# A change to a kernel

A Trainium2 kernel in raw Bass. Each change is traced through the code before it is run; then its result is given, and at the end why.

## The inputs

From the reference program:

~~~python
D_MODEL = 1024
BATCH = 1
SEQ = 128
DEPTH = 2
DEC_BATCH = 1
DEC_SEQ = 512
PAST_LEN = 128
GRID_W = 64
N_ATT_LAYERS = (DEPTH + 1) // 2
N_SSD_LAYERS = DEPTH // 2
EPS = 1e-6
MIX_W = D_MODEL
DA_HEADS = 4
DA_HD = 64
DA_QK_W = DA_HEADS * 2 * DA_HD
DA_V_W = DA_HEADS * 2 * DA_HD
POOL_W = MIX_W - DA_V_W
POOL_WINDOWS = (2, 4, 8, 16)
POOL_GROUPS = 4
POOL_GC = POOL_W // POOL_GROUPS
ATT_IN_W = 2 * DA_QK_W + DA_V_W + POOL_W
Q_BLOCK = 128
ROPE_THETA = 10000.0
ROPE_NF = DA_HD // 4
SSD_DI = 2 * D_MODEL
SSD_HEADDIM = 64
SSD_HEADS = SSD_DI // SSD_HEADDIM
SSD_GROUPS = 4
SSD_STATE = 128
SSD_CONV = 3
SSD_CHUNK = 128
SSD_XBC_W = SSD_DI + 2 * SSD_GROUPS * SSD_STATE
SSD_IN_W = SSD_DI + SSD_XBC_W + 2 * SSD_HEADS
D_FF = 2816
FFN_CONV = 3
kernel_name = "hybrid_diffusion_diffattn_pool_ssd_step"
~~~

The reference program's inputs, by name, type and shape:

~~~text
x_prompt: float32 [1, 128, 1024]
x_sample: float32 [1, 512, 1024]
cache_k: float32 [1, 1, 128, 4, 2, 64]
cache_v: float32 [1, 1, 128, 4, 128]
state_ssm_fwd: float32 [1, 1, 32, 64, 128]
state_ssm_bwd: float32 [1, 1, 32, 64, 128]
c: float32 [1, 1024]
c_ctx: float32 [1024]
ada_w: float32 [2, 1024, 6144]
ada_b: float32 [2, 6144]
norm_mix_g: float32 [2, 1024]
norm_ffn_g: float32 [2, 1024]
att_w_in: float32 [1, 1024, 2048]
att_lambda: float32 [1, 4, 64]
att_subln_g: float32 [1, 128]
pool_w: float32 [1, 4, 128, 128]
pool_scale: float32 [1, 512]
att_w_out: float32 [1, 1024, 1024]
ssd_w_in: float32 [1, 1024, 5184]
ssd_conv_w: float32 [1, 3, 3072]
ssd_conv_b: float32 [1, 3072]
ssd_dt_bias: float32 [1, 2, 32]
ssd_a_log: float32 [1, 2, 32]
ssd_d: float32 [1, 32]
ssd_norm_g: float32 [1, 2048]
ssd_w_out: float32 [1, 2048, 1024]
ffn_w_up: float32 [2, 1024, 5632]
ffn_conv_w: float32 [2, 3, 5632]
ffn_conv_b: float32 [2, 5632]
ffn_w_down: float32 [2, 2816, 1024]
final_norm_g: float32 [1024]
~~~

## The kernel

This version passes the check below. Parts that the changes do not touch are left out, as marked.

~~~python
import math
from contextlib import ExitStack
import numpy as np
import concourse.bass as bass
from concourse import mybir
F32 = mybir.dt.float32
F32R = mybir.dt.float32r
ALU = mybir.AluOpType
ACT = mybir.ActivationFunctionType
AXX = mybir.AxisListType.X
P = 128
D = 1024
# ... lines 13 to 19 left out
CHUNKS = 1 + NS // P
# ... lines 21 to 27 left out
GROUPS = 4
GH = 8
# ... lines 30 to 50 left out
PARAM_AT = {}
# ... lines 52 to 59 left out
    after = {}
# ... lines 61 to 65 left out
        for kind in ("rotq", "rotk", "trk"):
# ... lines 67 to 81 left out
    after[(15, 3)] = after.get((15, 3), []) + [("out", 0), ("out", 1)] + after.pop((16, 0)) + [("out", 2), ("pool", 3)]
# ... lines 83 to 94 left out
    for ev in schedule:
        if ev[0] in readers:
# ... lines 97 to 103 left out
def ssd_schedule():
    after = {}
# ... lines 106 to 110 left out
    for g in range(GROUPS):
# ... lines 112 to 120 left out
        for c in range(CHUNKS):
# ... lines 122 to 127 left out
            put(*slots[at - (0 if (g, c) == (GROUPS - 1, 1) else 2)], "seg", g, c)
            put(*slots[at + 2], "yd", g, c)
        put(*slots[10], "stT", g)
        if g == GROUPS - 1:
            for i, ks in ((6, (0, 1, 2, 3)), (10, (4, 5, 6)), (13, (7, 8, 9)), (16, (10, 11))):
                for k in ks:
                    put(*slots[i], "ynorm", g, k)
            for k, i in enumerate((9, 10, 11, 11, 13, 14, 14, 16, 17, 17, 19, 20)):
                put(*slots[i], "yout", g, k)
# ... lines 137 to 157 left out
class Steps:
    def __init__(self, eng, sem):
        self.eng, self.sem, self.n, self.off = eng, sem, 0, 0
# ... lines 161 to 163 left out
    def wait(self):
        self.eng.wait_ge(self.sem, self.off + self.n)
# ... lines 166 to 170 left out
def bc(ap, at, n):
    shape = list(ap.shape)
    return ap.unsqueeze(at).broadcast_to(shape[:at] + [n] + shape[at:])
def build(nc, A, O):
    with ExitStack() as ctx:
# ... lines 176 to 292 left out
        R = a("R", [P, 2, GH, P])
# ... lines 294 to 300 left out
        dt, acs, dec, wst, eacs = (a(n, [P, CHUNKS, 64]) for n in ("dt", "acs", "dec", "wst", "eacs"))
# ... lines 302 to 304 left out
        cbm = a("cbm", [P, 2, P])
# ... lines 306 to 313 left out
        R_mid = at("R_mid", [P, 2, GH, P], F32, aligned(g_at + 12 * W * 4))[0]
        R_last = at("R_last", [P, 2, GH, P], F32, aligned(h_at + 12 * W * 4))[0]
        N_MID, N_ALL = CHUNKS * (GROUPS - 1), CHUNKS * GROUPS
        def row_home(n):
            if n < N_MID:
                return (R, R_mid)[n % 2]
            return (R, R_last)[(n - N_MID) % 2]
        def row_before(n):
            return n - 1 if n == N_MID else n - 2
        def rows_in(n, d_):
            if n < N_MID:
                return (R_in, RM_in)[n % 2][d_], 16 * (n // 2 + 1)
            i = n - N_MID
            return (RL_in[d_], 16 * (i // 2 + 1)) if i % 2 else (R_in[d_], 16 * (-(-N_MID // 2) + i // 2 + 1))
# ... lines 328 to 356 left out
        def bank(b, n=512, o=0):
            return ps[:, 512 * b + o:512 * b + o + n]
        def sem(name):
            return ctx.enter_context(nc.semaphore(name))
# ... lines 361 to 382 left out
        memset_done = sem("memset_done")
        xt_ps = sem("xt_ps")
        xt_done = sem("xt_done")
        wdt_hi_done = sem("wdt_hi_done")
        lam_e = sem("lam_e")
        abc_done = sem("abc_done")
        lam_s = sem("lam_s")
        sv_moved = sem("sv_moved")
        ada_mm = sem("ada_mm")
        ada_rows = sem("ada_rows")
        ada_cols = sem("ada_cols")
        mod_done = sem("mod_done")
        sq_added = sem("sq_added")
        y_added = sem("y_added")
        sq_ready = sem("sq_ready")
        ss_done = sem("ss_done")
        ms_done = sem("ms_done")
        root_done = sem("root_done")
        diag_done = sem("diag_done")
        rb_done = sem("rb_done")
        t_done = sem("t_done")
        gain_done = sem("gain_done")
        shift_hi = sem("shift_hi")
        shift_lo = sem("shift_lo")
        raw_ready = sem("raw_ready")
        ffn_v = sem("ffn_v")
        h_hi_done = sem("h_hi_done")
        h_ready = sem("h_ready")
        att_mm = sem("att_mm")
        att_free_act = sem("att_free_act")
        att_free_dve = sem("att_free_dve")
        q_roped = sem("q_roped")
        k_roped = sem("k_roped")
        smax = sem("smax")
        att_a = sem("att_a")
        o_sqd = sem("o_sqd")
        o_root = sem("o_root")
        o_dg = sem("o_dg")
        o_hi = sem("o_hi")
        pool_y = sem("pool_y")
        pool_hi = sem("pool_hi")
        g_ready = sem("mix_ready")
        ffn_id = sem("ffn_id")
        ffn_silu = sem("ffn_silu")
        hm_done = sem("hm_done")
        ffn_hi = sem("ffn_hi")
        f_ready = sem("ffn_ready")
        dtT_mm = sem("dtT_mm")
        dtT_copied = sem("dtT_copied")
        dt_xb = sem("dt_xb")
        dt_exp = sem("dt_exp")
        da_done = sem("da_done")
        acs_done = sem("acs_done")
        tot_w = sem("tot_w")
        acs_exp = sem("acs_exp")
        ssd_mm = sem("ssd_mm")
        ssd_free_act = sem("ssd_free_act")
        ssd_free_dve = sem("ssd_free_dve")
        conv_id = sem("conv_id")
        conv_silu = sem("conv_silu")
# ... lines 443 to 448 stand in the diff
        y_ready = sem("y_ready")
        y_sqd = sem("y_sqd")
        y_ss = sem("y_ss")
        yr_ms = sem("yr_ms")
        yr_root = sem("yr_root")
        yr_dg = sem("yr_dg")
        yr_rb = sem("yr_rb")
        rbs_done = sem("rbs_done")
        fin_ps = sem("fin_ps")
        fin_y = sem("fin_y")
        so_x = sem("so_x")
        da_read = sem("da_read")
        pmat_in = sem("pmat_in")
        y_stored = [sem("y_stored0"), sem("y_stored1")]
        block = ctx.enter_context(nc.Block())
        def pcol(name, i=0):
            return par[:, PARAM_AT[name] + i:PARAM_AT[name] + i + 1]
        def modc(layer, j, k, s):
            i = layer * 48 + j * 8 + k
            return mod[:, i, s:s + 1]
        def h_done(n, k):
            return h_ready, 8 * n + k + 1
        def rrow(n):
            return rbs if n else rrow_att
        def sums(n):
            return sums0[:, :] if n == 0 else sums_[:, :]
        def acc_free(a_):
            ends = acc_ends[a_]
            return (acc_free_act if ends[0] == "act" else acc_free_dve), ends[1]
        acc_ends, count = [], {"act": 0, "dve": 0}
        for a_ in range(A_F1 + FFN_TILES):
            who = "dve"
            if A_E <= a_ < A_O and (a_ - A_E) % 10 >= 6:
                who = "act"
            count[who] += 1
            acc_ends.append((who, count[who]))
        def dve_accs(a_):
            assert acc_ends[a_][0] == "dve"
            return acc_ends[a_][1]
        def y_squares(k):
            return y_sums[:, :] if k == 0 else (y_sq if k < 12 else y_sq_end)[k % 2][:, 0:W]
        def att_end(key):
            who, n = ATT_END[ATT_USE[key]]
            return (att_free_act if who == "act" else att_free_dve), n
        def ssd_end(key):
            who, n = SSD_END[SSD_USE[key]]
            return (ssd_free_act if who == "act" else ssd_free_dve), n
        def att_col(t):
            return (t % 3) * 512 + (t // 3) * P if t < 12 else 1536 + (t - 12) * P
        def ssd_tile(e):
            g, i = divmod(e, 10)
            return ("b", 16 + g) if i == 0 else ("c", 20 + g) if i == 1 else ("x", 4 * g + i - 2) if i < 6 else \
                ("z", 4 * g + i - 6)
        def ssd_col(e):
            kind, m = ssd_tile(e)
            return m * P if kind == "z" else DI + m * P
        kp = "(k p) m -> p k m"
        w_att = A["att_w_in"][0].rearrange(kp, p=P)
        w_ao = A["att_w_out"][0].rearrange(kp, p=P)
        w_ssd = A["ssd_w_in"][0].rearrange(kp, p=P)
# ... lines 509 to 524 left out
        def _(sp):
# ... lines 526 to 673 left out
            def row_loads(n, d_):
                g, c = divmod(n, CHUNKS)
                if n == N_MID + 1:
# ... lines 677 to 679 left out
                src = scr_acs[c, 32 * d_ + g * GH:32 * d_ + (g + 1) * GH, :]
                sp.dma_start(row_home(n)[:, d_, :, :], src.partition_broadcast(P)).then_inc(rows_in(n, d_)[0], 16)
            def state_loads(g):
                if g:
                    sp.wait_ge(ssd_mm, SSD_USE[("init", g - 1, 1)] + 1)
                for d_, name in enumerate(("state_ssm_fwd", "state_ssm_bwd")):
                    src = A[name][0, 0, g * GH:(g + 1) * GH].rearrange("(q r) p n -> (r p) q n", r=2)
                    sp.dma_start(st_in[:, d_, :, :], src).then_inc(st_in_dma, 16)
            def state_stores(g):
                for d_, name in enumerate(("new_state_fwd", "new_state_bwd")):
                    dst = O[name][0, 0, g * GH:(g + 1) * GH].rearrange("(q r) p n -> (r p) q n", r=2)
                    sp.wait_ge(*ssd_end(("stT", g, d_)))
                    sp.dma_start(dst, st_out[:, :, :]).then_inc(st_stored, 16)
            def beside(tile):
                for ev in SSD:
                    if SSD_TILE[ev] != tile:
                        continue
                    if ev[0] == "init" and ev[2] == 1 and ev[1] + 1 < GROUPS:
                        state_loads(ev[1] + 1)
                    if ev[0] == "yd":
                        n = CHUNKS * ev[1] + ev[2]
                        after = () if n == N_MID - 2 else (n + 1, n + 2) if n in (N_MID - 1, N_MID) else (n + 2,)
                        for i in after if n != N_MID - 1 else (n + 1,):
# ... lines 703 to 748 left out
        def _(pool):
            nc.gpsimd.memset(ones[:, :], 1.0).then_inc(ones_done, 1)
            def split(j, t, i, k):
# ... lines 752 to 762 left out
                for n_, (a_, b_) in enumerate(cuts):
                    pool.wait_ge(w_hi_done, 2 * t + (1 + n_))
                    ins = nc.gpsimd.tensor_tensor(w_lo[j % 2][:, a_:b_, :], raw[j][:, a_:b_, :],
                                                  w_hi[j % 2][:, a_:b_, :].bitcast(F32), ALU.subtract)
# ... lines 767 to 779 left out
        def _(pe):
# ... lines 781 to 889 left out
            for ev in ATT:
                kind = ev[0]
                if kind == "mm":
# ... lines 893 to 907 left out
                    continue
                if kind == "mix":
                    continue
                if kind == "out":
                    out_first(OUT_FIRST[2 * ev[1]:2 * ev[1] + 2])
                    continue
                if kind == "S":
# ... lines 915 to 929 left out
                    continue
                b = att_begin(ev)
                if kind == "ada":
                    ada_steps((8 + 2 * ev[1], 9 + 2 * ev[1]), b).then_inc(att_mm, 1)
                    continue
                if kind == "turn":
                    ada_turn(ev[1], b).then_inc(att_mm, 1)
                    continue
# ... lines 938 to 1053 left out
            def ssd_begin(key):
                u = SSD_USE[key]
                if u >= 4:
                    who, n = SSD_END[u - 4]
                    pe.wait_ge(ssd_free_act if who == "act" else ssd_free_dve, n)
                return 4 + u % 4
            for ev in SSD:
                kind = ev[0]
                if kind == "mm":
# ... lines 1063 to 1080 left out
                    continue
                if kind == "dtT":
# ... lines 1083 to 1087 left out
                    continue
                if kind == "sum":
# ... lines 1090 to 1098 left out
                    continue
                if kind == "acsT":
                    pe.wait_ge(acs_done, 1)
                    for i in range(2):
                        b = ssd_begin(ev + (i,))
                        for c in (range(4) if i == 0 else (4,)):
                            ins = tr(bank(b, P, P * (c % 4))[0:64, :], acs[:, c, :], ident)
                        ins.then_inc(ssd_mm, 1)
                    continue
                g = ev[1]
                if kind == "seg":
                    continue
                if kind == "yout":
# ... lines 1112 to 1148 left out
                elif kind == "yd":
                    b = ssd_begin(ev)
                    for d_ in range(2):
                        pe.wait_ge(W_done, 2 * (CHUNKS * g + ev[2]) + d_ + 1)
                        for r in range(GH):
                            half = HD * (r % 2)
                            ins = mm(bank(b, P, (r // 2) * P)[half:half + HD, :], xdt[:, d_, r * HD:(r + 1) * HD],
                                     row_home(CHUNKS * g + ev[2])[:, d_, r, :], start=d_ == 0 and r < 2, stop=False, skip_group_check=True)
# ... lines 1157 to 1215 left out
        def _(act):
            A_ = nc.scalar.activation
            step = Steps(act, act_step)
            SCALE = HD ** -0.5
# ... lines 1220 to 1241 left out
            def high(n, k):
                act.wait_ge(gain_done, n + 1)
                hi, _ = h_at_k(n, k)
                for s_, cols in SEGS:
                    ins = A_(hi[:, cols], xT[:, k, cols], ACT.Copy, scale=gain1[:, n, k, s_:s_ + 1])
# ... lines 1247 to 1258 left out
            A_(a_bc[:, :], a_bc[:, :], ACT.Exp).then_inc(abc_done, 1)
            act.wait_ge(lam_s, 1)
            A_(small[:, 18:20], small[:, 16:18], ACT.Exp).then_inc(lam_e, 1)
# ... lines 1262 to 1264 left out
            for ev in ATT:
                kind = ev[0]
                if kind == "mm":
                    _, t, q = ev
                    if q == 3 and t < 12:
# ... lines 1270 to 1272 left out
                        for s_, cols in SEGS:
                            ins = A_(buf[:, cols], buf[:, cols], ACT.Identity, bias=buf[:, NP_ + s_:NP_ + s_ + 1])
                        ins.then_inc(raw_ready, 1)
                    continue
# ... lines 1277 to 1289 left out
                elif kind == "S":
                    _, h, j = ev
                    n = 5 * h + j
                    for c in range(2):
# ... lines 1294 to 1299 left out
                        A_(prob[j % 2][:, c, 0:P if j == 0 else KEYS], src, ACT.Exp, bias=small[:, i:i + 1],
                           scale=SCALE, accum_out=small[:, i + 4:i + 5]).then_inc(att_free_act, 1)
# ... lines 1302 to 1357 left out
            def ffn(l, t0, a0):
                wc = PARAM_AT["ffn_conv_w"] + l * 132
                n_ = 2 * l + 1
                for p, (m0, n) in enumerate(PARTS):
                    tp, ap = t0 + 2 * m0 + 8 * p, a0 + 2 * m0 + 8 * p
                    f0 = FT * l + m0
                    def pair(i):
                        for half, buf in enumerate((cg, cv)):
# ... lines 1366 to 1374 left out
                            for s_, cols in ((0, slice(0, S0)), (1, slice(S0, W))):
                                b_ = 24 + 2 * half + s_
                                ins = A_(buf[:, cols], acc(half)[:, cols], ACT.Identity, bias=small[:, b_:b_ + 1],
                                         scale=param_at(m + (wc + 44)))
# ... lines 1379 to 1394 left out
                            down(i)
            ffn(0, T_F0, T_F0)
            root(2)
            for k in range(KD):
                act.wait_ge(t_done, k + 1)
                for s_, cols in SEGS:
                    ins = A_(h_hi[:, k, cols], tn[k % 2][:, cols], ACT.Identity, bias=modc(1, 0, k, s_))
                ins.then_inc(h_hi_done, 1)
            act.wait_ge(dtT_mm, 1)
            A_(dt_T[:, :], bank(6, W, 512 - HALF)[0:64, :], ACT.Copy).then_inc(dtT_copied, 1)
            act.wait_ge(x_spilled, 32)
            def ssd_wait(key):
                act.wait_ge(ssd_mm, SSD_USE[key] + 1)
                return 4 + SSD_USE[key] % 4
            def conv_row(name, i):
                return par[:, PARAM_AT[name] + i:PARAM_AT[name] + i + 1]
            def y_high(k):
                if k == 0:
                    act.wait_ge(mm_done, T_E + 40)
                act.wait_ge(*ssd_end(("yd", k // 4, 4)))
                A_(y_hi[:, k, :], yg[:, k, :], ACT.Copy, scale=pcol("ssd_norm_g", k)).then_inc(yn_hi, 1)
                if k >= 3:
                    act.wait_ge(y_added, k - 2)
                A_(y_squares(k), yg[:, k, :], ACT.Square).then_inc(y_sqd, 1)
            def conv_buf(e):
                g, i = divmod(e, 10)
                return bT[g % 2] if i == 0 else cT[g % 2] if i == 1 else cx
            for ev in SSD:
                kind = ev[0]
                if kind == "mm":
                    _, e, q = ev
                    if q == 0:
                        continue
                    what, m = ssd_tile(e)
                    g, i = divmod(e, 10)
                    act.wait_ge(mm_done, T_E + e + 1)
                    if what == "z":
                        if e == 36:
                            act.wait_ge(ssd_mm, SSD_USE[("yd", GROUPS - 2, 3)] + 1)
                        A_(yg[:, m, :], acc(e % 2), ACT.Silu).then_inc(acc_free_act, 1)
                        continue
                    if i < 2 and g >= 2:
                        act.wait_ge(*ssd_end(("yd", g - 2, 4)))
                    if i == 2 and g:
                        act.wait_ge(*ssd_end(("trx", g - 1, 3, 1)))
                    if i > 2:
                        act.wait_ge(*ssd_end(("trx", g, i - 3, 1)))
                    buf = conv_buf(e)
                    A_(buf[:, :], acc(e % 2), ACT.Identity, bias=conv_row("ssd_conv_b", m),
                       scale=conv_row("ssd_conv_w", 24 + m)).then_inc(conv_id, 1)
                    act.wait_ge(acc_free_dve, dve_accs(A_E + e))
                    A_(buf[:, :], buf[:, :], ACT.Silu).then_inc(conv_silu, 1)
                    continue
                g = ev[1]
                if kind == "ynorm":
                    y_high(ev[2])
                elif kind == "dtT":
                    act.wait_ge(dt_xb, 1)
                    step(A_(dt_e, dt_x, ACT.Abs))
                    step.wait()
                    A_(dt_e, dt_e, ACT.Exp, scale=-1.0).then_inc(dt_exp, 1)
                elif kind == "acsT":
                    act.wait_ge(tot_w, 1)
                    A_(eacs[:, :, :], acs[:, :, :], ACT.Exp)
                    A_(dec[:, :, :], dec[:, :, :], ACT.Exp)
                    A_(wst[:, :, :], wst[:, :, :], ACT.Exp).then_inc(acs_exp, 1)
                    for i in range(2):
                        b = ssd_wait(ev + (i,))
                        A_(acsT[:, 512 * i:512 + 128 * i], bank(b, 512 - 384 * i)[0:64, :], ACT.Copy
                           ).then_inc(ssd_free_act, 1)
                elif kind in ("trB", "trx"):
                    for i in range(2):
                        b = ssd_wait(ev + (i,))
                        cs = slice(1, CHUNKS) if i == 0 else slice(0, 1)
                        dst = b_tok[g % 2][:, cs, :] if kind == "trB" else \
                            x_tok[g % 2][:, cs, ev[2] * P:(ev[2] + 1) * P]
                        if g >= 2 and i == 0 and (kind == "trB" or ev[2] == 0):
                            act.wait_ge(*ssd_end(("yd", g - 2, 4)))
                            act.wait_ge(st_done, CS_AT[("csf", g - 2, 3)] + 1)
                        A_(dst, bank(b, P * (4 if i == 0 else 1)).rearrange("p (c n) -> p c n", n=P), ACT.Copy
                           ).then_inc(ssd_free_act, 1)
                elif kind == "init":
                    d_ = ev[2]
                    b = ssd_wait(ev)
                    if g:
                        act.wait_ge(ssd_mm, SSD_USE[("yo", g - 1, 4, 1)] + 1)
                    A_(st_f[1][:, :] if d_ == 0 else st_b[:, 3, :], bank(b), ACT.Copy).then_inc(ssd_free_act, 1)
                elif kind == "seg":
                    n = 5 * g + ev[2]
                    c = ev[2]
# ... lines 1485 to 1490 stand in the diff
                        step(ins)
                        step.wait()
                        A_(R_[:, d_, :, :], R_[:, d_, :, :], ACT.Exp, scale=-1.0).then_inc(seg_exp, 1)
                elif kind == "stT":
                    for d_ in range(2):
                        b = ssd_wait(ev + (d_,))
                        if g or d_:
                            act.wait_ge(st_stored, 16 * (2 * g + d_))
                        A_(st_out[:, :, :], bank(b).rearrange("p (q n) -> p q n", q=4), ACT.Copy
                           ).then_inc(ssd_free_act, 1)
            for k in range(12, 16):
                y_high(k)
            act.wait_ge(yr_ms, 1)
            A_(small[:, 8:13], small[:, 0:5], ACT.Sqrt).then_inc(yr_root, 1)
            act.wait_ge(x_back, 32)
            act.wait_ge(mod_done, ADA_LAST + 1)
            for hi, i, _, _, k0, k1 in H2_PADS:
                ins = A_(hi[:, i:i + k1 - k0, PADS], mod[:, 72 + k0:72 + k1, :], ACT.Copy)
            ins.then_inc(shift_hi, 1)
            for m in range(KD):
                square(3, m, (so_x, m + 1), sq[m % 2][:, :], before=m < 7)
                if m == 7:
                    A_(h_hi[:, 7, PADS], mod[:, 79, :], ACT.Copy).then_inc(shift_hi, 1)
            root(3)
            ffn(1, T_F1, A_F1)
            act.wait_ge(ms_done, 5)
            A_(small[:, 8:13], small[:, 0:5], ACT.Sqrt).then_inc(root_done, 1)
        @block.vector
        def _(dve):
            tt, ts, stt, cp = nc.vector.tensor_tensor, nc.vector.tensor_scalar, nc.vector.scalar_tensor_tensor, \
                nc.vector.tensor_copy
            step = Steps(dve, dve_step)
            RANGES = ((0, slice(0, NP_)), (1, slice(S0, S0 + NS)))
            f32 = lambda ap: ap.bitcast(F32)
            step(nc.vector.memset(xT[:, :, PADS], 0.0))
            step(nc.vector.memset(rrow_att[:, PADS], 1.0))
            nc.vector.memset(sv_in[:, :, :], 0.0).then_inc(memset_done, 1)
            dve.wait_ge(par_ps, 1)
            step(cp(par[:, 0:512], bank(4)))
            step.wait()
            cp(par[:, 512:N_PARAM], bank(5, N_PARAM - 512)).then_inc(par_done, 1)
            def ada_row_out(m):
                dve.wait_ge(ada_mm, ada_done(4 * m + 3))
                cp(ada_row_of(m)[:, 0:2 * P], bank(6, 2 * P)).then_inc(ada_rows, 1)
            def mod_out(m, b):
                i = 8 * ADA_J[m]
                dst = mod[:, i:i + 8, :].rearrange("p (q j) s -> p q j s", j=2)
                src = bank(b, 2 * P).rearrange("p (j q x) -> p q j x", j=2, q=4)[:, :, :, 0:2]
                bias = par[:, PARAM_AT["ada_b"] + i:PARAM_AT["ada_b"] + i + 8].rearrange("p (q j) -> p q j", j=2)
                return tt(dst, src, bc(bias, 3, 2), ALU.add)
            def mod_evac(m, b=6):
                dve.wait_ge(ada_cols, m + 1 - (3 if m >= 5 else 0))
                mod_out(m, b).then_inc(mod_done, 1)
            def gain(n, after):
                ks = slice(0, KD)
                dve.wait_ge(mod_done, after)
                l, j = n // 2, 1 + 3 * (n % 2)
                name = "norm_mix_g" if n % 2 == 0 else "norm_ffn_g"
                g0, c0 = PARAM_AT[name] + 8 * l, l * 48 + j * 8
                stt(gain1[:, n, ks, :], mod[:, c0 + ks.start:c0 + ks.stop, :], 1.0,
                    bc(par[:, g0 + ks.start:g0 + ks.stop], 2, 2), ALU.add, ALU.mult).then_inc(gain_done, 1)
            def inv_root(n):
                dve.wait_ge(ss_done, n + 1)
                ts(small[:, 0:5], bank(7, 5), 1.0 / D, EPS, ALU.mult, ALU.add).then_inc(ms_done, 1)
                dve.wait_ge(root_done, n + 1)
                step(nc.vector.reciprocal(small[:, 48:53], small[:, 8:13]))
                step.wait()
            def add_square(n, m, buf):
# ... lines 1559 to 1561 left out
                tt(sums(n), sums(n), buf[:, :], ALU.add).then_inc(sq_added, 1)
            def low(n, k):
# ... lines 1564 to 1566 left out
                for s_, cols in RANGES:
                    ins = stt(lo[:, cols], xT[:, k, cols], gain1[:, n, k, s_:s_ + 1], f32(hi[:, cols]), ALU.mult,
                              ALU.subtract)
                    (step(ins) if s_ == 0 else ins.then_inc(h_ready, 1))
            def shift_low(n):
# ... lines 1572 to 1574 left out
                tt(h_lo[:, :, PADS], mod[:, i:i + 8, :], f32(h_hi[:, :, PADS]), ALU.subtract).then_inc(shift_lo, 1)
            def root_row(n):
                inv_root(n)
                tt(diag[:, :, :], bc(ident, 1, CHUNKS), bc(small[:, 48:53], 2, P), ALU.mult).then_inc(diag_done, 1)
            def row(n):
# ... lines 1580 to 1582 left out
                for s_, cols in RANGES:
                    step(cp(rrow(n)[:, cols], bank(4, P) if s_ == 0 else bank(5)))
                step.wait()
            def scale(slot, n):
                step(tt(acc(slot), acc(slot), rrow(n)[:, :], ALU.mult))
                step.wait()
            def side_pads(slot):
                step(cp(acc_wide(slot)[:, 0:W + 2:W + 1], acc(slot)[:, PADS]))
# ... lines 1591 to 1605 left out
            step.wait()
            step(nc.vector.tensor_reduce(small[:, 16:17], lam_in[:, 0, :], AXX, ALU.add))
            nc.vector.tensor_reduce(small[:, 17:18], lam_in[:, 2, :], AXX, ALU.add).then_inc(lam_s, 1)
            dve.wait_ge(wdt_hi_done, 1)
            step(tt(wdt_lo[:, :, :], wdt[:, :, :], f32(wdt_hi[:, :, :]), ALU.subtract))
            step(ts(small[:, 22:23], pcol("att_subln_g"), 1.0 - LAM_INIT, None, ALU.mult))
            dve.wait_ge(abc_done, 1)
            step(ts(a_bc[:, :], a_bc[:, :], -1.0, None, ALU.mult))
            dve.wait_ge(lam_e, 1)
            step(tt(small[:, 20:21], small[:, 19:20], small[:, 18:19], ALU.subtract))
            step.wait()
            step(ts(small[:, 21:22], small[:, 20:21], -LAM_INIT, None, ALU.add))
            step.wait()
            def att_zeros():
# ... lines 1620 to 1625 left out
                step.wait()
# ... lines 1627 to 1630 left out
            for ev in ATT:
                kind = ev[0]
                if kind == "mm":
                    _, t, q = ev
                    if q != 3:
                        continue
# ... lines 1637 to 1650 left out
                    else:
                        g = t - 12
                        dve.wait_ge(mm_done, t + 1)
                        if g:
                            step.wait()
# ... lines 1656 to 1660 left out
                        for d_ in range(g + 1):
# ... lines 1662 to 1666 left out
                            step(tt(dst[:, nlo:nhi], s_[:, nlo + a0_:nhi + a0_], s_[:, nlo + b0_:nhi + b0_], ALU.add))
                            step.wait()
# ... lines 1669 to 1674 left out
                        step.wait()
                        step(tt(pooled[:, 0:NP_], pooled[:, 0:NP_], pb[0][:, 8:8 + NP_], ALU.subtract))
                        tt(pooled[:, S0:S0 + NS], pooled[:, S0:S0 + NS], pb[0][:, 152:152 + NS], ALU.subtract
                           ).then_inc(pool_y, 1)
                        dve.wait_ge(pool_y, g + 1)
                    continue
                if kind == "ada":
                    b = att_wait(ev)
                    m, part = divmod(ev[1] + 4, 2)
                    if part == 0:
                        cp(ada_row_of(m)[:, :], bank(b, 2 * P)).then_inc(att_free_dve, 1)
                    else:
                        dve.wait_ge(*att_end(("ada", ev[1] - 1)))
                        tt(ada_row_of(m)[:, :], ada_row_of(m)[:, :], bank(b, 2 * P), ALU.add).then_inc(att_free_dve, 1)
                        dve.wait_ge(*att_end(ev))
                        nc.vector.memset(small[:, 60:61], 0.0).then_inc(ada_rows, 1)
                    continue
                if kind == "turn":
# ... lines 1693 to 1696 left out
                    continue
                if kind in ("rotq", "rotk"):
# ... lines 1699 to 1704 left out
                    step.wait()
                    tt(rtmp, bank(b), rope[:, 1, :], ALU.mult).then_inc(att_free_dve, 1)
                    step(tt(sam, sam, rope[:, 0, :], ALU.mult))
                    if kind == "rotq":
                        step(cp(qz[0:64, 0, 0:P], src[0:64, 0:P]))
                        step(cp(qz[64:128, 1, 0:P], src[64:128, 0:P]))
                        step.wait()
                        step(tt(qz[0:64, 0, P:], sam[0:64, :], rtmp[0:64, :], ALU.add))
                        step(tt(qz[64:128, 1, P:], sam[64:128, :], rtmp[64:128, :], ALU.add))
                        step.wait()
                        nc.vector.memset(small[:, 62:63], 0.0).then_inc(q_roped, 1)
                    else:
                        dve.wait_ge(att_mm, ATT_USE[("trk", h)] + 1)
                        step(cp(kT[:, 0:P], src[:, 0:P]))
                        step.wait()
                        step(tt(kT[:, P:P + NS], sam, rtmp, ALU.add))
                        step.wait()
                        nc.vector.memset(small[:, 61:62], 0.0).then_inc(k_roped, 1)
                elif kind == "S":
                    _, h, j = ev
                    for c in range(2):
# ... lines 1726 to 1729 left out
                        step.wait()
                        ts(small[:, i:i + 1], small[:, 54 + c:55 + c], -HD ** -0.5, None, ALU.mult
                           ).then_inc(smax, 1)
                elif kind == "mix":
# ... lines 1734 to 1738 left out
                    step.wait()
# ... lines 1740 to 1742 left out
                    step(ts(att[j % 2][:, 0:n], prob[j % 2][:, 0, 0:n], small[:, 56:57], None, ALU.mult))
                    step.wait()
                    stt(att[j % 2][:, 0:n], prob[j % 2][:, 1, 0:n], small[:, 58:59], att[j % 2][:, 0:n], ALU.mult,
                        ALU.add).then_inc(att_a, 1)
                    dve.wait_ge(att_a, 5 * h + j + 1)
                    t_before[j % 2] = ATT_USE[("T", h, j)]
                elif kind == "ssO":
                    h = ev[1]
                    b = att_wait(ev)
                    ts(small[:, 32:37], bank(b, 5), 1.0 / P, EPS, ALU.mult, ALU.add).then_inc(att_free_dve, 1)
                    dve.wait_ge(o_root, h + 1)
                    step(nc.vector.reciprocal(small[:, 45:50], small[:, 40:45]))
                    step.wait()
                    if h:
                        dve.wait_ge(att_mm, ATT_USE[("rbO", h - 1)] + 1)
                    tt(o_diag[:, :, :], bc(ident, 1, CHUNKS), bc(small[:, 45:50], 2, P), ALU.mult
                       ).then_inc(o_dg, 1)
                elif kind == "rbO":
# ... lines 1761 to 1764 left out
                    for s_, cols in RANGES:
                        rbp = bank(b, P) if s_ == 0 else bank(b + 1)
                        ins = stt(o_nrm[:, cols], o_sb[:, cols], small[:, 22:23], rbp, ALU.mult, ALU.mult)
                        (step(ins) if s_ == 0 else ins.then_inc(att_free_dve, 1))
                    dve.wait_ge(o_hi, h + 1)
                    tt(g_lo[:, h, :], o_nrm[:, :], f32(g_hi[:, h, :]), ALU.subtract).then_inc(g_ready, 1)
                elif kind == "pool":
# ... lines 1772 to 1775 left out
                    ts(pmul[:, :], bank(b, W, 512 - HALF), pcol("pool_scale", g), None, ALU.mult
                       ).then_inc(att_free_dve, 1)
                    dve.wait_ge(pool_hi, g + 1)
                    tt(g_lo[:, 4 + g, :], pmul[:, :], f32(g_hi[:, 4 + g, :]), ALU.subtract).then_inc(g_ready, 1)
            def col(t_, m):
                return t_[:, m, :] if isinstance(m, int) else t_[:, bass.ds(m, 1), :]
            def residual(l, j, m, slot):
                for s_, cols in RANGES:
# ... lines 1784 to 1788 left out
                    ins = stt(x_, acc(slot)[:, cols], gate, x_, ALU.mult, ALU.add)
# ... lines 1790 to 1804 left out
            def ffn(l, t0, a0):
# ... lines 1806 to 1809 left out
                step(stt(nws[:, :], par[:, wc:wc + 44], -1.0, par[:, wc + 44:wc + 88], ALU.mult, ALU.subtract))
                step.wait()
                step(tt(nws[:, :], nws[:, :], par[:, wc + 88:wc + 132], ALU.subtract))
                root_row(n_)
                for p, (m0, n) in enumerate(PARTS):
# ... lines 1815 to 1820 left out
                    def pair(i):
                        for half, buf in enumerate((cg, cv)):
# ... lines 1823 to 1826 left out
                            scale(half, n_)
                            side_pads(half)
                            nw = nws[:, m:m + 1] if isinstance(m, int) else nws[:, bass.ds(m, 1)]
                            ts(small[:, 24 + 2 * half:26 + 2 * half], acc(half)[:, PADS], nw, pcol_at(m + bc_), ALU.mult,
                               ALU.add).then_inc(ffn_v, 1)
                            dve.wait_ge(ffn_id, 2 * i + (2 * f0 + half + 1))
                            src = acc_wide(half)
                            step(stt(buf[:, :], src[:, 0:W], pcol_at(m + wc), buf[:, :], ALU.mult, ALU.add))
                            step.wait()
                            stt(buf[:, :], src[:, 2:W + 2], pcol_at(m + (wc + 88)), buf[:, :], ALU.mult,
                                ALU.add).then_inc(acc_free_dve, 1)
# ... lines 1838 to 1845 left out
                        tt(col(g_lo, i), hm[:, :], f32(col(g_hi, i)), ALU.subtract).then_inc(f_ready, 1)
# ... lines 1847 to 1880 left out
            def low_2(k):
                dve.wait_ge(h_hi_done, 16 + k + 1)
                for s_, cols in RANGES:
                    ins = stt(h_lo[:, k, cols], tn[k % 2][:, cols], modc(1, 0, k, s_), f32(h_hi[:, k, cols]),
                              ALU.add, ALU.subtract)
                    (step(ins) if s_ == 0 else ins.then_inc(h_ready, 1))
            for k in range(KD):
                if k >= 2:
                    dve.wait_ge(*h_done(2, k - 2))
                for s_, cols in RANGES:
                    rbp = bank(4, P) if s_ == 0 else bank(5)
                    ins = stt(tn[k % 2][:, cols], xT[:, k, cols], gain1[:, 2, k, s_:s_ + 1], rbp, ALU.mult, ALU.mult)
# ... lines 1893 to 1899 left out
            c64 = lambda ap: ap.rearrange("p (c x) -> p c x", c=CHUNKS)
            def chain(ins):
                step(ins)
                step.wait()
            def series(powers):
                for k in powers:
                    chain(tt(dt_p, dt_p, dt_z, ALU.mult))
                    chain(ts(dt_p, dt_p, 1.0 / k, None, ALU.add))
            def time_steps(e):
                if e == 0:
                    dve.wait_ge(dt_exp, 1)
                    chain(ts(dt_s, dt_e, 2.0, None, ALU.add))
# ... lines 1912 to 1914 left out
                    chain(ts(dt_p, dt_z, 1.0 / 17, 1.0 / 15, ALU.mult, ALU.add))
                elif e == 1:
                    series((13, 11, 9, 7))
                elif e == 2:
                    series((5, 3, 1))
                    chain(stt(dt_p, dt_p, 2.0, dt_s, ALU.mult, ALU.mult))
                    chain(stt(dt[:, :, :], c64(dt_x), 0.0, c64(dt_p), ALU.max, ALU.add))
                    tt(da3, dt[:, :, :], bc(a_bc[:, :], 1, CHUNKS), ALU.mult).then_inc(da_done, 1)
            def ssd_wait(key):
                dve.wait_ge(ssd_mm, SSD_USE[key] + 1)
                return 4 + SSD_USE[key] % 4
            def per_head(t_, c, d_, g):
                return bc(t_[:, c, 32 * d_ + GH * g:32 * d_ + GH * (g + 1)], 2, HD)
            h64 = lambda ap: ap.rearrange("p (r x) -> p r x", x=HD)
            def y_low(k):
                dve.wait_ge(yn_hi, k + 1)
                dve.wait_ge(y_sqd, k + 1)
                stt(y_lo[:, k, :], yg[:, k, :], pcol("ssd_norm_g", k), f32(y_hi[:, k, :]), ALU.mult, ALU.subtract
                    ).then_inc(y_ready, 1)
                if k:
                    if k > 1:
                        dve.wait_ge(y_added, k - 1)
                    tt(y_sums[:, :], y_sums[:, :], y_squares(k), ALU.add).then_inc(y_added, 1)
            def weigh(ev):
                kind, g, c = ev
                i = CS_AT[ev]
                if i >= 2:
                    dve.wait_ge(ssd_mm, SSD_USE[CS_LIST[i - 2]] + 1)
                tt(h64(xw[i % 2][:, :]), h64(x_tok[g % 2][:, c, :]), per_head(wst, c, 0 if kind == "csf" else 1, g),
                   ALU.mult).then_inc(xw_done, 1)
            def skip_term(g, c):
                if c >= 2:
                    dve.wait_ge(ssd_mm, SSD_USE[("yd", g, c - 2)] + 1)
                elif g:
                    dve.wait_ge(ssd_mm, SSD_USE[("yd", g - 1, 4)] + 1)
                return tt(h64(y1[c % 2][:, :]), h64(x_tok[g % 2][:, c, :]), bc(d_bc[:, GH * g:GH * (g + 1)], 2, HD),
                          ALU.mult)
            n_id = 0
            for ev in SSD:
                kind = ev[0]
                if kind == "mm":
                    _, e, q = ev
                    what, m = ssd_tile(e)
                    if q == 0:
                        continue
                    g, i = divmod(e, 10)
                    if what == "z":
                        continue
                    buf = bT[g % 2] if i == 0 else cT[g % 2] if i == 1 else cx
                    n_id += 1
                    dve.wait_ge(conv_id, n_id)
                    src = acc(e % 2)
                    at_w = PARAM_AT["ssd_conv_w"] + m
                    chain(stt(buf[:, 1:W], src[:, 0:W - 1], par[:, at_w:at_w + 1], buf[:, 1:W], ALU.mult, ALU.add))
                    stt(buf[:, 0:W - 1], src[:, 1:W], par[:, at_w + 48:at_w + 49], buf[:, 0:W - 1], ALU.mult, ALU.add
                        ).then_inc(acc_free_dve, 1)
                    if e in (1, 2):
                        time_steps(e)
                    continue
                if kind == "dtT":
                    b = ssd_wait(ev)
                    tt(c64(dt_x), c64(bank(b, 320)), bc(dtb_bc[:, :], 1, CHUNKS), ALU.add).then_inc(ssd_free_dve, 1)
                    dve.wait_ge(*ssd_end(ev))
                    nc.vector.memset(small[:, 60:61], 0.0).then_inc(dt_xb, 1)
                    time_steps(0)
                    continue
                if kind == "sum":
                    b = ssd_wait(ev + (0,))
                    cp(acs[:, :, :], c64(bank(b, 320))).then_inc(ssd_free_dve, 1)
                    b = ssd_wait(ev + (1,))
                    cp(dec[:, :, :], c64(bank(b, 320))).then_inc(ssd_free_dve, 1)
                    dve.wait_ge(*ssd_end(ev + (1,)))
                    tt(wst[:, :, :], dec[:, :, :], acs[:, :, :], ALU.subtract).then_inc(tot_w, 1)
                    nc.vector.memset(small[:, 60:61], 0.0).then_inc(acs_done, 1)
                    continue
                if kind == "acsT":
                    dve.wait_ge(acs_exp, 1)
                    tt(wst[:, :, :], wst[:, :, :], dt[:, :, :], ALU.mult).then_inc(da_read, 1)
                    dve.wait_ge(da_read, 1)
# ... lines 1994 to 2000 stand in the diff
                xt = x_tok[g % 2][:, c, :]
                if kind == "init" and c == 0:
                    dve.wait_ge(*ssd_end(("trx", g, 3, 1)))
                    weigh(("csb", g, 4))
                elif kind in ("csb", "csf"):
                    if kind == "csb" and c == 4:
                        dve.wait_ge(*ssd_end(("init", g, 1)))
                    d_ = 0 if kind == "csf" else 1
                    if CS_LIST.index(ev) + 1 < len(CS_LIST):
                        after = CS_LIST[CS_LIST.index(ev) + 1]
                        if after[1] == g:
                            weigh(after)
                    b = ssd_wait(ev)
                    if c == 0:
                        if g:
                            dve.wait_ge(ssd_mm, SSD_USE[("stT", g - 1, 1)] + 1)
                        cp(st_p[:, d_, :], bank(b)).then_inc(ssd_free_dve, 1)
                        dve.wait_ge(*ssd_end(ev))
                        nc.vector.memset(small[:, 60:61], 0.0).then_inc(st_done, 1)
                    else:
                        old = st_f[c % 2][:, :] if d_ == 0 else st_b[:, c - 1, :]
                        new = st_f[(c + 1) % 2][:, :] if d_ == 0 else st_b[:, c - 2, :]
                        chain(tt(h64(st_tmp[:, :]), h64(old), per_head(dec, c, d_, g), ALU.mult))
                        tt(new, st_tmp[:, :], bank(b), ALU.add).then_inc(ssd_free_dve, 1)
                        dve.wait_ge(*ssd_end(ev))
                        nc.vector.memset(small[:, 60:61], 0.0).then_inc(st_done, 1)
                elif kind == "cb":
                    n = 5 * g + c
                    b = ssd_wait(ev)
                    if n:
                        dve.wait_ge(W_done, 2 * n)
                    tt(cbm[:, :, :], bc(bank(b, P), 1, 2), masks, ALU.mult).then_inc(ssd_free_dve, 1)
                    if c == 0:
                        skip_term(g, 0).then_inc(y_done, 1)
                    if n:
                        dve.wait_ge(R_used, 2 * n)
                    else:
                        dve.wait_ge(acs_stored, 16)
                    for d_ in range(2):
                        step(tt(h64(xdt[:, d_, :]), h64(xt), per_head(dt, c, d_, g), ALU.mult))
                    dve.wait_ge(*ssd_end(ev))
                    step.wait()
                    for d_ in range(2):
                        dve.wait_ge(seg_exp, 2 * n + d_ + 1)
                        R_ = row_home(n)
                        tt(R_[:, d_, :, :], R_[:, d_, :, :], bc(cbm[:, d_, :], 1, GH), ALU.mult).then_inc(W_done, 1)
                elif kind == "yd":
                    b = ssd_wait(ev)
                    if c == 0:
                        dve.wait_ge(acc_free_act, acc_ends[A_E + 10 * g + 9][1])
                    dst = yg[:, 4 * g:4 * g + 4, chunk_col(c):chunk_col(c) + P]
                    tt(dst, bank(b).rearrange("p (q n) -> p q n", q=4), dst, ALU.mult).then_inc(ssd_free_dve, 1)
                elif kind == "yo":
                    y_ = y1[c % 2][:, :]
                    chain(skip_term(g, c))
                    for d_ in range(2):
                        b = ssd_wait(ev + (d_,))
                        tt(h64(y2[:, :]), h64(bank(b)), per_head(eacs, c, d_, g), ALU.mult).then_inc(ssd_free_dve, 1)
                        dve.wait_ge(*ssd_end(ev + (d_,)))
                        ins = tt(y_, y_, y2[:, :], ALU.add)
                        if d_ == 0:
                            chain(ins)
                        else:
                            ins.then_inc(y_done, 1)
                            dve.wait_ge(y_done, 5 * g + c + 1)
            for k in range(12, 16):
                y_low(k)
            dve.wait_ge(y_ss, 1)
            ts(small[:, 0:5], bank(6, 5), 1.0 / DI, EPS, ALU.mult, ALU.add).then_inc(yr_ms, 1)
            dve.wait_ge(yr_root, 1)
            chain(nc.vector.reciprocal(small[:, 48:53], small[:, 8:13]))
            tt(diag[:, :, :], bc(ident, 1, CHUNKS), bc(small[:, 48:53], 2, P), ALU.mult).then_inc(yr_dg, 1)
            dve.wait_ge(yr_rb, 1)
            step(cp(rbs[:, 0:NP_], bank(6, P)))
            step(cp(rbs[:, S0:S0 + NS], bank(7)))
            step.wait()
            nc.vector.memset(small[:, 60:61], 0.0).then_inc(rbs_done, 1)
            dve.wait_ge(x_back, 32)
            dve.wait_ge(shift_hi, 3)
            for hi, i, lo, j, k0, k1 in H2_PADS:
                ins = tt(lo[:, j:j + k1 - k0, PADS], mod[:, 72 + k0:72 + k1, :], f32(hi[:, i:i + k1 - k0, PADS]),
                         ALU.subtract)
                (step(ins) if k1 < 7 else ins.then_inc(shift_lo, 1))
            for m in range(KD):
                dve.wait_ge(mm_done, so_done(m))
                buf = tn[m % 2]
                for s_, cols in RANGES:
                    ins = stt(buf[:, cols], acc(so_slot(m))[:, cols], modc(1, 2, m, s_), rbs[:, cols], ALU.mult, ALU.mult)
                    (step(ins) if s_ == 0 else ins.then_inc(acc_free_dve, 1))
                dve.wait_ge(acc_free_dve, dve_accs(A_O) + m)
                for s_, cols in RANGES:
                    ins = tt(xT[:, m, cols], xT[:, m, cols], buf[:, cols], ALU.add)
                    (step(ins) if s_ == 0 else ins.then_inc(so_x, 1))
                dve.wait_ge(so_x, m + 1)
                if m:
                    low(3, m - 1)
                if m >= 2:
                    add_square(3, m - 1, sq[(m - 1) % 2])
            add_square(3, 7, sq[1])
            low(3, 7)
            dve.wait_ge(shift_hi, 4)
            tt(h_lo[:, 7, PADS], mod[:, 79, :], f32(h_hi[:, 7, PADS]), ALU.subtract).then_inc(shift_lo, 1)
            ffn(1, T_F1, A_F1)
            inv_root(4)
            dve.wait_ge(fg_in, 16)
            for c in range(CHUNKS):
                dve.wait_ge(fin_ps, c + 1)
                if c >= 2:
                    dve.wait_ge(y_stored[c % 2], 16 * (c // 2))
                src = bank(4, D) if c % 2 == 0 else bank(2, D)
                stt(y_out[c % 2][:, :], src, small[:, 48 + c:49 + c], fg_bc[:, :], ALU.mult, ALU.mult
# ... lines 2112 to 2156 left out
~~~

## The check

Each version is built for the chip and then run in the instruction-level simulator with its race detector on. The run must end, and the outputs must be finite and agree with the reference within bounds. A version can fail by a data race, a semaphore race, a deadlock, NaN or inf, wrong values, a read of memory that it has not written, or a refusal by the build. The simulator fills memory that was never written with NaN and refuses most reads of bytes that still belong to an earlier tile.

## Change 1, to the kernel above

~~~diff
--- before.py
+++ after.py
@@ -443,6 +443,7 @@
         xw_done = sem("xw_done")
         st_done = sem("st_done")
         seg_exp = sem("seg_exp")
+        seg_diff = sem("seg_diff")
         W_done = sem("W_done")
         y_done = sem("y_done")
         yn_hi = sem("yn_hi")
@@ -1485,6 +1486,10 @@
                     for d_ in range(2):
                         act.wait_ge(*rows_in(n, d_))
                         R_ = row_home(n)
+                        if d_ and n < N_MID:
+                            act.wait_ge(seg_diff, n + 1)
+                            A_(R_[:, d_, :, :], R_[:, d_, :, :], ACT.Exp).then_inc(seg_exp, 1)
+                            continue
                         for r in range(GH):
                             i = 32 * d_ + GH * g + r
                             ins = A_(R_[:, d_, r, :], R_[:, d_, r, :], ACT.Relu, bias=acs[:, c, i:i + 1], scale=-1.0)
@@ -1994,7 +1999,17 @@
                     continue
                 if kind == "ynorm":
                     y_low(ev[2])
-                if kind in ("ynorm", "yout", "seg"):
+                if kind == "seg":
+                    n = CHUNKS * ev[1] + ev[2]
+                    if n < N_MID:
+                        dve.wait_ge(*rows_in(n, 1))
+                        R_ = row_home(n)
+                        for r in range(GH):
+                            i = 32 + GH * ev[1] + r
+                            ins = ts(R_[:, 1, r, :], R_[:, 1, r, :], acs[:, ev[2], i:i + 1], 0.0, ALU.subtract, ALU.min)
+                        ins.then_inc(seg_diff, 1)
+                    continue
+                if kind in ("ynorm", "yout"):
                     continue
                 g = ev[1]
                 c = ev[2] if len(ev) > 2 else 0
~~~

### Trace

1. The hunks, in order.
- Hunk 1 adds the semaphore `seg_diff`.
- Hunk 2, ScalarE "seg" branch: for `d_ == 1` and `n < N_MID` it waits on `seg_diff >= n + 1`, runs one `Exp` in place on `R_[:, 1, :, :]`, increments `seg_exp`, and skips the Relu loop, `step(ins)` and `step.wait()`.
- Hunk 3, VectorE: a new "seg" branch for `n < N_MID` waits on `rows_in(n, 1)`, runs 8 `ts` (subtract, min) in place on `R_[:, 1, r, :]` with pointer scalar `acs[:, c, i:i + 1]`, and increments `seg_diff` on the last.

2. Constants. `range(4) if i == 0 else (4,)` and `c64(bank(b, 320))` give `CHUNKS = 5`. `N_MID = 5 * 3 = 15`, `N_ALL = 20`. ScalarE uses `n = 5 * g + ev[2]`, VectorE `n = CHUNKS * ev[1] + ev[2]`; these are equal. New code runs for n = 0..14; n = 15..19 keep the old path.

3. Is the value the same? Old: `exp(-relu(acs - R))`, from Relu with `scale=-1.0`, `bias=acs`, then Exp with `scale=-1.0`. New: `exp(min(R - acs, 0))`. Since `-max(acs - R, 0) = min(R - acs, 0)`, both agree. The argument is at most 0, so no inf arises. Index: old `32 * d_ + GH * g + r` at `d_ = 1` is `32 + 8g + r`, as in the new line: n = 0 gives 32..39, n = 7 (g = 1, c = 2) gives 40..47, n = 14 gives 48..55, all below 64.

4. Operands. `R_[:, 1, r, :]` is a [128, 128] SBUF slice, in and out identical, with no partial overlap. `acs[:, c, i:i + 1]` is a [128, 1] SBUF scalar starting at partition 0, as does `R_`. `R_mid` is declared F32; the body of `a` is left out. The call form (pointer scalar, immediate, two ops) is an ordinary `tensor_scalar`. One further semaphore; the list at lines 361 to 382 is left out, so no total is formed.

5. Counts of `seg_diff`. One increment per n, in SSD order. ScalarE waits for n + 1: n = 0 needs 1, n = 7 needs 8, n = 14 needs 15, the final value. This holds if "seg" events come in rising n. The printed wait `seg_exp >= 2 * n + d_ + 1` assumes that order, and `seg_exp` still gets two increments per n, d_ = 0 then d_ = 1. Only VectorE increments `seg_diff`. The Trainium skill, "PSUM — Partial Sum Buffer", states that the VectorE queue is strict FIFO and that an increment attached to an engine instruction fires at its completion; the eight `ts` write disjoint slices and the last carries the increment, so the Exp is covered.

6. Read of `R_[:, 1]` after the DMA. `row_loads` increments `rows_in(n, d_)[0]` by 16, and VectorE waits on `rows_in(n, 1)`: n = 0 `R_in[1] >= 16`, n = 1 `RM_in[1] >= 16`, n = 7 `RM_in[1] >= 64`, n = 14 `R_in[1] >= 128`. ScalarE keeps the same wait. The refill for n + 2 is issued in `beside` at "yd" n; its wait lines are left out. Whatever follows `W_done` or the "yd" matmul follows the new writes too: `W_done` 2n + 2 follows `seg_exp` 2n + 2, which follows `seg_diff` n + 1.

7. Read of `acs` on VectorE. The writer is `cp(acs[:, :, :], ...).then_inc(ssd_free_dve, 1)` in "sum", on the same engine. The Trainium skill, "VectorE: DVE Perf Modes", warns that a same-engine read of a per-partition scalar needs a semaphore. `dve.wait_ge(*ssd_end(ev + (1,)))` follows in "sum" and counts past the `acs` copy. "sum" precedes any "seg" in effect, because the rows come from `scr_acs`, which derives from "acsT", which waits `acs_done`. ScalarE only reads `acs` (`A_(eacs, acs, Exp)`). That line orders the read.

8. What goes with the skipped `step.wait()` on ScalarE. `Steps` counts in Python, so dropping `step(ins)` and its wait together keeps `act_step` consistent. Neighbours: Exp on `R_[:, 0]` precedes Exp on `R_[:, 1]`, disjoint halves. The d_ = 0 `step.wait()` stays, so earlier ScalarE work is still fenced once per n. The dropped wait additionally fenced only the d_ = 0 Exp, whose consumer waits on `seg_exp` 2n + 1 by itself. The later in-place multiply `tt(R_[:, d_], R_[:, d_], bc(cbm...))` on VectorE waits `seg_exp >= 2n + 2`, hence comes after both the new `ts` and the Exp.

9. Deadlock: VectorE now blocks at "seg" n on the row DMA, and ScalarE blocks on VectorE. TensorE, ScalarE and VectorE walk `SSD` in one order. A cycle needs something that the wait depends on to stand later in the VectorE stream.
- The DMA for n: ScalarE already blocked at the position of "seg" n on `rows_in(n, 1)`. The load is triggered by "yd" n − 2 (for n ≤ 14). If it needed VectorE work placed after "seg" n, VectorE would now hang where ScalarE did not. `put(*slots[at - 2], "seg", g, c)` and `put(*slots[at + 2], "yd", g, c)` place them four slots apart; the definition of `at` is left out. With two buffers, "seg" n must follow the load, which follows "yd" n − 2 on TensorE, which needs `W_done` from "cb" n − 2. So the question is whether "cb" n − 2 precedes "seg" n in the list. "cb" n − 2 waits on `seg_exp` 2(n − 2) + 2 and its placement is left out. The printed slots hint at the stride: group slot indices run to about 20 over 40 (tile, half) positions, and for overlap-free order a stride of at least 2 slots per chunk puts "yd" n − 2 at or before `at − 2` of chunk n. This is not provable from the printed lines.
- n = 0, 1: rows need `acsT` copies on ScalarE, after `tot_w` and `ssd_mm`; VectorE supplies `tot_w` in "sum", and its "acsT" branch waits on `acs_exp` and increments `da_read`.
- VectorE work before "seg" n that needs ScalarE work after "seg" n: such a wait would stall the VectorE before `seg_diff`. Printed waits of earlier events point to the same or earlier events: "mm" uses `conv_id` of the same event, "cb" n′ uses `seg_exp` of n′, "ynorm" uses its own k. `acc_free_act` in "yd" c = 0 needs tile 10g + 9, and `ssd_end(("trx", g, 3, 1))` in "init"; their list positions are left out.

10. The exception `(g, c) == (GROUPS - 1, 1)` is n = 16, and the irregular loads at n = 15, 16 lie outside `n < N_MID`. The guard excludes exactly the trips where the load order departs from n − 2, so the new wait meets only the regular pattern.

11. Weighing. Values, indices, counts and data ordering all close on printed lines. No fault is shown. The one open item is a possible wait cycle through the unprinted slot order, possible but not demonstrated. The riskiest new access is the VectorE in-place write of `R_[:, 1]`, closed before by `dve.wait_ge(*rows_in(n, 1))` and after by `act.wait_ge(seg_diff, n + 1)`. The forecast is that the version passes.

Verdict before the run: it passes the check (chance of passing: 80 in 100).

### Result

The version passed the check. It also gave the right result on a Trainium2 chip.

## Why change 1 passed

A near version produced NaN or inf:

~~~text
NonfiniteError: dt.float32@R_158_set+1280:[[2048, 128], [1, 128]]_acted has 1407 nonfinite elements, 8.587646484375%
~~~

From that version to this one (the hunks that bear on the fault; 3 others are left out):

~~~diff
--- before.py
+++ after.py
@@ -1486,8 +1487,14 @@
                         act.wait_ge(*rows_in(n, d_))
                         R_ = row_home(n)
+                        if d_ and n < N_MID:
+                            act.wait_ge(seg_diff, n + 1)
+                            A_(R_[:, d_, :, :], R_[:, d_, :, :], ACT.Exp).then_inc(seg_exp, 1)
+                            continue
                         for r in range(GH):
                             i = 32 * d_ + GH * g + r
-                            ins = A_(R_[:, d_, r, :], R_[:, d_, r, :], ACT.Exp, bias=acs[:, c, i:i + 1], scale=-1.0)
-                        ins.then_inc(seg_exp, 1)
+                            ins = A_(R_[:, d_, r, :], R_[:, d_, r, :], ACT.Relu, bias=acs[:, c, i:i + 1], scale=-1.0)
+                        step(ins)
+                        step.wait()
+                        A_(R_[:, d_, :, :], R_[:, d_, :, :], ACT.Exp, scale=-1.0).then_inc(seg_exp, 1)
                 elif kind == "stT":
                     for d_ in range(2):
@@ -1993,5 +2000,15 @@
                 if kind == "ynorm":
                     y_low(ev[2])
-                if kind in ("ynorm", "yout", "seg"):
+                if kind == "seg":
+                    n = CHUNKS * ev[1] + ev[2]
+                    if n < N_MID:
+                        dve.wait_ge(*rows_in(n, 1))
+                        R_ = row_home(n)
+                        for r in range(GH):
+                            i = 32 + GH * ev[1] + r
+                            ins = ts(R_[:, 1, r, :], R_[:, 1, r, :], acs[:, ev[2], i:i + 1], 0.0, ALU.subtract, ALU.min)
+                        ins.then_inc(seg_diff, 1)
+                    continue
+                if kind in ("ynorm", "yout"):
                     continue
                 g = ev[1]
@@ -2042,6 +2059,5 @@
                         dve.wait_ge(seg_exp, 2 * n + d_ + 1)
                         R_ = row_home(n)
-                        stt(R_[:, d_, :, :], R_[:, d_, :, :], 1.0, bc(cbm[:, d_, :], 1, GH), ALU.min, ALU.mult
-                            ).then_inc(W_done, 1)
+                        tt(R_[:, d_, :, :], R_[:, d_, :, :], bc(cbm[:, d_, :], 1, GH), ALU.mult).then_inc(W_done, 1)
                 elif kind == "yd":
                     b = ssd_wait(ev)
~~~

The change moves the clamp of the backward half to VectorE for n = 0..14 and keeps it ahead of the exponential. The easiest place to break was that clamp. `ts(R_[:, 1, r, :], R_[:, 1, r, :], acs[:, ev[2], i:i + 1], 0.0, ALU.subtract, ALU.min)` gives min(R − acs, 0), which equals the old −relu(acs − R). So the unscaled `ACT.Exp` sees an argument of at most 0. `act.wait_ge(seg_diff, n + 1)` holds that Exp until the eighth `ts` completes, and `dve.wait_ge(*rows_in(n, 1))` holds the `ts` until the rows land.

The near version ran `ACT.Exp` with `bias=acs[:, c, i:i + 1], scale=-1.0` directly on the rows. That sign is the opposite of this version's; it gives the same value only if `acs` was stored negated, which the printed hunks do not show. It clamped only afterwards, by `ALU.min` against 1.0 on VectorE. Positive differences therefore reached Exp and overflowed.

The message names one 128 × 128 slice of `R_158`, with 1407 of 16384 elements nonfinite. The row length 2048 is 2 × 8 × 128. If the offset 1280 counts elements, it is `d_` = 1, `r` = 2, likely an output of that Exp loop.

The rule comes from the check and the message: inf on the way fails, even where a later min would remove it. The near version on a chip: not run.

The trace in hindsight. At least two statements are false, without effect on the verdict. Step 6 has the refill for n + 2 issued at "yd" n, but `beside` issues none at n = 13 and loads n + 1 = 15, again into `R`, at n = 14. Step 10 says that the guard excludes exactly the irregular trips, but it also excludes n = 17..19, which are loaded at "yd" n − 2. Step 3 decided it: "The argument is at most 0, so no inf arises", the property that the near version lacked. Steps 5 to 7 closed the ordering.

Step 9 rested on left-out lines (`at`, the positions of "cb", the load waits), and its slot stride was a guess that it marked as unprovable. Step 6 rested on the unprinted refill waits, step 5 on an assumed rising order of "seg" events, and step 10 read the purpose of the guard from partly printed lines. The run ended, so the feared wait cycle does not exist in this schedule. The correct result on the chip is separate evidence.

To carry over. When part of an exponent's computation moves to another engine, check that the clamp still comes before the Exp with the same sign, and that the Exp is ordered after the last clamping instruction's completion, for example by a wait on a semaphore incremented by that instruction, by a later compute instruction of that engine or by a drain of it.
